# A change to a kernel

A Trainium2 kernel in raw Bass. Each change is traced through the code before it is run; then its result is given, and at the end why.

## The inputs

From the reference program:

~~~python
D_MODEL = 1024
BATCH = 1
SEQ = 256
DEPTH = 1
DEC_BATCH = 8
DEC_SEQ = 1
PAST_LEN = 2048
PAGE_SIZE = 128
D_CONV = D_MODEL // 2
CONV_GROUPS = 4
CONV_WIDTH = 3
D_REC = D_MODEL // 2
N_REC_HEADS = 4
HEAD_K = D_REC // N_REC_HEADS
HEAD_V = D_REC // N_REC_HEADS
D_MIX = D_CONV + D_REC
CHUNK = 64
N_META = 16
N_EXPERTS = 32
TOP_K = 4
D_FF = D_MODEL
SWIGLU_LIMIT = 7.0
SWIGLU_ALPHA = 1.702
EPS = 1e-5
SPLIT_SIZES = (D_CONV, D_CONV, D_CONV, D_REC, D_REC, D_REC, D_REC)
SPLIT_POINTS = tuple(int(p) for p in np.cumsum(SPLIT_SIZES)[:-1])
D_IN = sum(SPLIT_SIZES)
kernel_name = "hymba_conv_hgrn2_moe_step"
_drawn_inputs = setup_inputs
def setup_inputs(seed: int = 0) -> dict:
    key = jax.random.key(seed)
    ks = jax.random.split(key, 20)
    f32 = jnp.float32
    nrm = lambda k, shape, s: jax.random.normal(k, shape, f32) * s
    return {
        "x_prompt": nrm(ks[0], (BATCH, SEQ, D_MODEL), 1.0),
        "x_sample": nrm(ks[1], (DEC_BATCH, DEC_SEQ, D_MODEL), 1.0),
        "state_conv": nrm(ks[2], (DEPTH, DEC_BATCH, CONV_WIDTH - 1, D_CONV), 1.0),
        "state_rec": nrm(ks[3], (DEPTH, DEC_BATCH, N_REC_HEADS, HEAD_K, HEAD_V), 0.5),
        "meta_tokens": nrm(ks[4], (N_META, D_MODEL), 1.0),
        "norm_mix": 1.0 + nrm(ks[5], (DEPTH, D_MODEL), 0.02),
        "w_in": nrm(ks[6], (DEPTH, D_MODEL, D_IN), D_MODEL ** -0.5),
        "conv_w": nrm(ks[7], (DEPTH, CONV_WIDTH, D_CONV), CONV_WIDTH ** -0.5),
        "rec_lower_bound": nrm(ks[8], (DEPTH + 1, D_REC), 0.1),
        "rec_norm": 1.0 + nrm(ks[9], (DEPTH, D_REC), 0.02),
        "w_out": nrm(ks[10], (DEPTH, D_MIX, D_MODEL), D_MIX ** -0.5),
        "norm_ffn": 1.0 + nrm(ks[11], (DEPTH, D_MODEL), 0.02),
        "router_w": nrm(ks[12], (DEPTH, D_MODEL, N_EXPERTS), D_MODEL ** -0.5),
        "router_b": nrm(ks[13], (DEPTH, N_EXPERTS), 0.01),
        "expert_w1": nrm(ks[14], (DEPTH, N_EXPERTS, D_MODEL, 2 * D_FF), D_MODEL ** -0.5),
        "expert_b1": nrm(ks[15], (DEPTH, N_EXPERTS, 2 * D_FF), 0.01),
        "expert_w2": nrm(ks[16], (DEPTH, N_EXPERTS, D_FF, D_MODEL), D_FF ** -0.5),
        "expert_b2": nrm(ks[17], (DEPTH, N_EXPERTS, D_MODEL), 0.01),
        "norm_final": 1.0 + nrm(ks[18], (D_MODEL,), 0.02),
    }
def setup_inputs(seed=0):
    import zlib
    import numpy as np
    out = dict(_drawn_inputs(seed))
    spreads = {}
    factors = {'rec_norm': 2.934,
     'expert_b1': 8.0,
     'expert_b2': 8.0,
     'norm_final': 8.447,
     'router_b': 3.802}
    for name, (base, spread) in spreads.items():
        noise = np.random.default_rng([zlib.crc32(name.encode()), seed]).standard_normal(out[name].shape)
        drawn = base * np.exp(spread * noise) if base else spread * noise
        out[name] = __import__('jax').numpy.asarray(drawn.astype(out[name].dtype))
    for name, factor in factors.items():
        out[name] = (out[name] * factor).astype(out[name].dtype)
    return out
~~~

## The kernel

This version passes the check below. Parts that the changes do not touch are left out, as marked.

~~~python
import concourse.bass as bass
from concourse import mybir
from contextlib import ExitStack
F32 = mybir.dt.float32
BF16 = mybir.dt.bfloat16
U32 = mybir.dt.uint32
I32 = mybir.dt.int32
ALU = mybir.AluOpType
ACT = mybir.ActivationFunctionType
AX = mybir.AxisListType
P = 128
D = 1024
KT = D // P
HALF = D // 2
NS, NM, NP = 8, 16, 256
S0C, P0C = 0, NS + NM
TOK = NS + NM + NP
NT = NP + NS
HEADS = 4
E = 32
TOPK = 4
CAP = 64
PASSES = -(-NT // CAP)
LEVELS = 7
EPS = 1e-5
LIMIT = 7.0
ALPHA = 1.702
BG, CG, HV, QG, FX, IV, OG = range(7)
ORDER = [2, 0, 1]
TILE_COL = [P0C, P0C + P, 0]
TILE_ROWS = [P, P, NS + NM]
WIDE = [4 * P, 4 * P, P]
def bcast(ap, shape):
    return ap.to_broadcast(shape)
def build_step(nc, x_prompt, x_sample, state_conv, state_rec, meta_tokens, norm_mix, w_in, conv_w,
# ... lines 36 to 39 left out
    with ctx:
        def sem(name):
            return ctx.enter_context(nc.semaphore(name))
        w1r = ctx.enter_context(nc.sbuf_tensor("w1r", [P, 8, 2048], F32))
        w2r = ctx.enter_context(nc.sbuf_tensor("w2r", [P, 8, 2048], F32))
        ARENA = 20440 + 0
        mem = ctx.enter_context(nc.sbuf_tensor("mem", [P, ARENA], F32))
        top = [0]
        def take(n):
            a = top[0]
            top[0] += n
            assert top[0] <= ARENA, top[0]
            return mem[:, a:a + n]
# ... lines 53 to 68 left out
        qC = take(2 * 512)
# ... lines 70 to 79 left out
        def cut(ap, n):
            return ap.rearrange("p (a n) -> p a n", n=n)
        def from_(ap, n, at=0):
            return mem[:, ap.offset + at:ap.offset + at + n]
        spans3, blocks3 = cut(spans, P), cut(blocks, P)
        lb3, xT3, kk3, logf3, vtok3, sog3 = cut(lb2, 512), cut(xT, TOK), cut(kk, 512), cut(logf, 512), cut(vtok, 512), cut(sog, 512)
        qC3, kkC3, qS3, kS3, qhat3, srec3 = cut(qC, 512), cut(kkC, 512), cut(qS, 32), cut(kS, NS), cut(qhat, 512), cut(srec, 512)
        bx3, yT3, router3 = cut(bx, TOK), cut(yT, TOK), cut(router_sb, E)
# ... lines 88 to 108 left out
        ex3 = cut(hi[:, 0:1024], 512)
        wl3 = cut(hi[:, 1024:2048], 512)
        sc3 = cut(hi[:, 2048:3072], 512)
        vdiag = hi[:, 3072:4096]
        s0 = lo.rearrange("p (h b v) -> p h b v", h=HEADS, b=NS)
        ftmp3 = cut(yT[:, 0:1536], 512)
        lbtmp = yT[:, 1536:2048]
        v_heads = lb2[:, 512:1024]
        lb_s3 = cut(from_(ctmp, 2 * P), P)
        tail3 = cut(yT[:, 1120:2144], 512)
        fS3 = cut(lb2[:, 256:256 + HEADS * NS], NS)
        ssum = from_(kkC, 1024)
        hs_tmp = from_(qC, 512)[0:NS, :]
        crow = qhat[0:2 * NS, 0:512]
        ncrow = lb2[0:2 + 2 * NS, 512:1024]
        sogS, oS = lb2[:, 0:128], lb2[:, 128:256]
        h3 = cut(from_(kk, 3 * D), D)
        hn3 = cut(from_(vtok, 3 * D), D)
        hnT3 = cut(xT[:, 0:KT * NT], NT)
        gffn = qhat
        b2_sb = bx[0:E, 0:D]
        route = from_(spans, 2 * LEVELS * P)
        logits3 = cut(route[:, 0:96], E)
        top8 = cut(route[:, 96:120], 8)
        idx8 = cut(route[:, 120:144].bitcast(U32), 8)
# ... lines 134 to 146 left out
        ones = route[:, 800:800 + P]
        combT = route[0:E, 928:928 + NT]
        logitT = route[:, 1200:1200 + NT]
        eq_all = from_(qhat, 3 * TOPK * E).rearrange("p (i j e) -> p i j e", i=3, j=TOPK)
# ... lines 151 to 162 left out
        ps = ctx.enter_context(nc.psum_tensor("ps", [P, 8, 512], F32))
        psA = ps[:, 0:2, :].rearrange("p a n -> p (a n)")
        x_in = [sem(f"x_in{i}") for i in range(3)]
        gain_in, lb_in, crow_in, s0_in, const_in, xres_in, gffn_in, b2_in, gfin_in = [
            sem(n) for n in ("gain_in", "lb_in", "crow_in", "s0_in", "const_in", "xres_in",
                             "gffn_in", "b2_in", "gfin_in")]
# ... lines 169 to 191 left out
        state_ps, state_sb, o_ps, osq_sb, oss_sb, ortd_sb, yrec_sb, yT_ps, yTrec_sb, hs_sb = [
            sem(n) for n in ("state_ps", "state_sb", "o_ps", "osq_sb", "oss_sb", "ortd_sb", "yrec_sb", "yT_ps",
                             "yTrec_sb", "hs_sb")]
        vdiag_sb, outer_ps, snew_sb, os_ps, os_sb = [
            sem(n) for n in ("vdiag_sb", "outer_ps", "snew_sb", "os_ps", "os_sb")]
        mix_ps, h_sb, h_sq, hrstd_act, hn_sb, hnT_ps, hnT_act, hnT_dve, logit_ps = [
            sem(n) for n in ("mix_ps", "h_sb", "h_sq", "hrstd_act", "hn_sb", "hnT_ps", "hnT_act", "hnT_dve",
                             "logit_ps")]
# ... lines 200 to 205 left out
        w1_used, w2_used, b1_used, glu_sb, sig_sb, lin_sb, gl_sb, act_sb, actT_ps, actT_sb, y_sb = [
            sem(n) for n in ("w1_used", "w2_used", "b1_used", "glu_sb", "sig_sb", "lin_sb", "gl_sb", "act_sb",
                             "actT_ps", "actT_sb", "y_sb")]
        rows_ps, added, late_sb, fin_sum, fin_sb, route_const = [
            sem(n) for n in ("rows_ps", "added", "late_sb", "fin_sum", "fin_sb", "route_const")]
        STEPS = [(c, l) for c in range(2) for l in range(LEVELS + 1)]
        PIECES = []
# ... lines 213 to 222 left out
        PROJ = [(g, j) for j in range(4) for g in (BG, HV)] + [(CG, j) for j in range(4)]
        SCHEDULE = []
# ... lines 225 to 228 left out
        SCORES = [p for p in PIECES if p[0] in ("diag", "score")]
        def score_no(s):
            return SCORES.index(("score", s))
        def w_group(g):
            return w_in[0].rearrange("(t p) n -> p t n", p=P)[:, :, g * 512:(g + 1) * 512]
        def slots(ring, a):
            return ring[:, a:a + 2, :].rearrange("p a n -> p (a n)")
# ... lines 236 to 238 left out
        wout_sb = [cut(slots(w1r, 6), D), cut(slots(w2r, 0), D)]
        w1_v = expert_w1[0].rearrange("e (t p) n -> e t p n", p=P)
        w2_v = expert_w2[0].rearrange("e (r a p) n -> e r p a n", a=2, p=P)
        block = ctx.enter_context(nc.Block())
        def run_passes(eng, first, later):
            first(0)
            eng.wait_ge(max_sb, 1)
            most = eng.value_load(maxcount_i[0:1, 0:1], min_val=0, max_val=NT)
            with eng.If(most > CAP):
                with eng.Fori(1, PASSES) as c:
                    with eng.If(most > c * CAP):
                        later(c)
        def each_expert(eng, c, body, start=0):
            with eng.Fori(start, E // 2 - 1) as i:
                for k in range(2):
                    body(c, i, k, False)
            body(c, E // 2 - 1, 0, False)
            body(c, E // 2 - 1, 1, True)
        def num(c, i, k):
            return c * E + i * 2 + k
        def use(c, i):
            return c * (E // 2) + i
        @block.sync
        def _(sp):
# ... lines 263 to 271 left out
            sp.dma_start(w_sb[HV], w_group(HV)).then_inc(win_in[HV], 16)
            sp.wait_ge(xT_ps, KT)
            for h in range(HEADS):
                sp.dma_start(s0[:, h], state_rec[0, :, h].rearrange("b k v -> k b v")).then_inc(s0_in, 16)
# ... lines 276 to 278 left out
            sp.wait_ge(q_ps, HEADS)
            sp.dma_start(wout_sb[0], wout_v[:, 0:4, :]).then_inc(wout_in[0], 16)
            sp.wait_ge(iv_ps, 3)
            sp.dma_start(wout_sb[1], wout_v[:, 4:8, :]).then_inc(wout_in[1], 16)
            def load_w1(t, e):
                sp.dma_start(w1r[:, t, :], w1_v[e, t]).then_inc(w1_in[t], 16)
            def load_w2(k, r, e):
                sp.dma_start(cut(w2r[:, 4 * k + r, :], D), w2_v[e, r]).then_inc(w2_in[4 * k + r], 16)
            def load_b1(e):
                sp.dma_start(b1r, expert_b1[0, e:e + 1, :] if isinstance(e, int)
                             else expert_b1[0, bass.ds(e, 1), :]).then_inc(b1_in, 16)
            sp.wait_ge(og_ps, 3)
            load_w2(0, 2, 0)
# ... lines 292 to 323 left out
            def load(c, i, k, last):
                n = num(c, i, k)
                e = i * 2 + k
                sp.wait_ge(b1_used, n)
                load_b1(e)
                for t in range(8):
                    sp.wait_ge(w1_used, n * 8 - 7 + t)
                    load_w1(t, e)
                for r in range(4):
                    sp.wait_ge(w2_used, n * 4 - 7 + r)
                    load_w2(k, r, e)
            run_passes(sp, lambda c: each_expert(sp, c, load, start=1), lambda c: each_expert(sp, c, load))
            for i in range(2):
                sp.wait_ge(fin_sb, i + 1)
                sp.dma_start(y_prompt[0, i * P:(i + 1) * P, :], h3[:, i]).then_inc(out_done, 16)
            sp.wait_ge(fin_sb, 3)
            sp.dma_start(y_sample[:, 0, :], h3[0:NS, 2]).then_inc(out_done, 16)
            sp.wait_ge(conv_out, 32)
            sp.wait_ge(rec_out, 16)
            sp.wait_ge(out_done, 16 * 3)
        @block.gpsimd
        def _(pool):
            linked = [0]
            def link(ins):
                linked[0] += 1
                ins.then_inc(pool_link, 1)
                pool.wait_ge(pool_link, linked[0])
            def keep(ap, op, base, chan, pattern, fill=0.0):
                return pool.affine_select(out=ap, in_=ap, compare_op=op, fill=fill, base=base,
                                          pattern=pattern, channel_multiplier=chan)
# ... lines 354 to 394 left out
            for i in range(2):
                pool.dma_start(h3[:, i], x_prompt[0, i * P:(i + 1) * P, :]).then_inc(xres_in, 16)
            pool.dma_start(h3[0:NS, 2], x_sample[:, 0, :]).then_inc(xres_in, 16)
            pool.wait_ge(o_ps, 2)
            pool.dma_start(gffn, norm_ffn[0].unsqueeze(0).to_broadcast([P, D])).then_inc(gffn_in, 16)
            pool.wait_ge(nconv_sb, 1)
            pool.wait_ge(yconv_sb, 4)
            pool.dma_start(b2_sb, expert_b2[0]).then_inc(b2_in, 16)
            pool.wait_ge(ncrow_sb, 1)
            pool.dma_start(new_conv_prompt[0, 0], ncrow[0:2, :]).then_inc(conv_out, 16)
# ... lines 405 to 413 left out
            pool.memset(row_valid, 1.0)
            pool.memset(ones_b, 1.0)
            pool.memset(strict_b, 1.0)
            link(pool.memset(stack, 0.0))
            pool.affine_select(out=row_valid[:, 2:3], in_=row_valid[:, 2:3], compare_op=ALU.is_ge, fill=0.0,
                               base=NS - 1, pattern=[[0, 1]], channel_multiplier=-1)
            keep(strict_b, ALU.is_ge, -1, -1, [[1, P]])
            for g in range(4):
                last = keep(stack, ALU.not_equal, -32 * g, 1, [[-1, E]], 1.0)
                if g < 3:
                    link(last)
            last.then_inc(route_const, 1)
            pool.wait_ge(rows_ps, 3)
            pool.dma_start(gfin, norm_final.unsqueeze(0).to_broadcast([P, D])).then_inc(gfin_in, 16)
        @block.scalar
        def _(act):
            act.dma_start(gain_rows[0:8, :], norm_mix[0].rearrange("(t p) -> t p", p=P)).then_inc(gain_in, 16)
            act.dma_start(gain_rows[8:20, :], conv_w[0].rearrange("j (g p) -> (j g) p", p=P)).then_inc(gain_in, 16)
            act.dma_start(gain_rows[20:24, :], rec_norm[0].rearrange("(g p) -> g p", p=P)).then_inc(gain_in, 16)
            act.dma_start(crow, state_conv[0].rearrange("b i n -> (b i) n")).then_inc(crow_in, 16)
            act.dma_start(lb2, rec_lower_bound.rearrange("a n -> (a n)").unsqueeze(0).to_broadcast([P, D]))\
                .then_inc(lb_in, 16)
            act.wait_ge(ident_sb, 1)
            act.activation(small[:, 110:111], small[:, 111:112], ACT.Square)
            for i in range(3):
                r = TILE_ROWS[i]
                act.wait_ge(x_in[i], 32 if i == 2 else 16)
                last = act.activation(xn3[0:r, i], x3[0:r, i], ACT.Square, accum_out=ssq[0:r, i:i + 1])
                last.then_inc(x_sq, 1)
# ... lines 443 to 449 left out
            act.wait_ge(gains_sb, 1)
            for t in range(0, KT, 2):
                act.wait_ge(xT_ps, t + 1)
                act.activation(xT3[:, t], ps[:, t, 0:TOK], ACT.Copy, scale=gmix[:, t:t + 1]).then_inc(xT_act, 1)
            act.wait_ge(lb_sub, 1)
            act.activation(lb2, lb2, ACT.Exp).then_inc(lb_exp, 1)
# ... lines 456 to 462 left out
            for i in range(3):
                act.wait_ge(iv_ps, i + 1)
                act.activation(vtok3[:, i, 0:WIDE[i]], ps[:, 5 + i, 0:WIDE[i]], ACT.Copy).then_inc(v_sb, 1)
            for h in range(HEADS):
                act.wait_ge(q_ps, h + 1)
                act.activation(qC3.rearrange("p c (h t) -> p c h t", h=HEADS)[:, :, h],
                               ps[:, h % 2, P0C:TOK].rearrange("p (c t) -> p c t", c=2), ACT.Copy)
                act.activation(qS3[:, h], ps[:, h % 2, 0:32], ACT.Copy).then_inc(q_sb, 1)
            for i in range(2):
                act.wait_ge(og_ps, i + 1)
# ... lines 473 to 476 left out
            for i in range(2):
                act.wait_ge(kkT_ps, i + 1)
                act.activation(kkC3[:, i], ps[:, i, :], ACT.Copy).then_inc(kkT_sb, 1)
            act.wait_ge(kkT_ps, 3)
            act.activation(kS3, ps[:, 5, 0:P].rearrange("p (h b) -> p h b", h=HEADS)[:, :, 0:NS],
                           ACT.Copy).then_inc(kkT_sb, 1)
            tails = 0
            for what, a in SCHEDULE:
                if what == "proj" and a[0] == BG:
                    j = a[1]
                    act.wait_ge(bg_ps, j + 1)
                    if j:
                        act.wait_ge(bx_sb, j)
                    act.activation(ctmp, ps[:, 5, 0:TOK], ACT.Copy).then_inc(bg_sb, 1)
                if what == "span":
                    act.wait_ge(span_ps, a + 1)
# ... lines 493 to 499 left out
                        act.wait_ge(khat_sb, tails - 2)
                    act.activation(tail3[:, tails % 2, 0:WIDE[a]], ps[:, 4, 0:WIDE[a]], ACT.Exp)\
                        .then_inc(tail_exp, 1)
            for c in range(2):
                act.wait_ge(o_ps, c + 1)
                act.activation(ex3[:, c], ps[:, c, :], ACT.Square).then_inc(osq_sb, 1)
            act.wait_ge(os_sb, 1)
            act.activation(tail3[:, 0, 0:P], oS, ACT.Square, accum_out=ossq[:, 8:9]).then_inc(osq_sb, 1)
            act.wait_ge(oss_sb, 2)
            act.wait_ge(osq_sb, 3)
            act.activation(orstd, ossq, ACT.Sqrt, bias=eps_col, scale=1.0 / P).then_inc(ortd_sb, 1)
            act.wait_ge(mix_ps, 1)
            act.activation(hs_tmp, ps[32:32 + NS, 2, :], ACT.Copy).then_inc(hs_sb, 1)
            for n, i in enumerate(ORDER):
                r = [P, P, NS][i]
                act.wait_ge(h_sb, n + 1)
                act.activation(hn3[0:r, i], h3[0:r, i], ACT.Square, accum_out=hssq[0:r, i:i + 1]).then_inc(h_sq, 1)
                act.wait_ge(h_sq, n + 1)
                act.activation(hrstd[0:r, i:i + 1], hssq[0:r, i:i + 1], ACT.Sqrt, bias=eps_col[0:r],
                               scale=1.0 / D).then_inc(hrstd_act, 1)
            act.wait_ge(hnT_ps, 1)
            act.activation(hnT3[:, :, 2 * P:NT], ps[:, 3, 0:KT * NS].rearrange("p (t b) -> p t b", t=KT), ACT.Copy)
            for i in range(2):
                act.wait_ge(hnT_ps, i + 2)
                act.activation(hnT3[:, 0:4, i * P:(i + 1) * P],
                               ps[:, (0, 6)[i], :].rearrange("p (t b) -> p t b", t=4), ACT.Copy).then_inc(hnT_act, 1)
            act.wait_ge(logitT_ps, 1)
            act.activation(logitT, ps[:, 2, 0:NT], ACT.Copy).then_inc(logitT_sb, 1)
            act.wait_ge(gate_sub, 1)
            act.activation(gate4, gate4, ACT.Exp).then_inc(gate_exp, 1)
            def copy_xg(n):
                act.wait_ge(xg_ps, n + 1)
                act.activation(xg, ps[:, 2, :], ACT.Copy).then_inc(xg_sb, 1)
            def copy_xgT(n):
                act.wait_ge(xgT_ps, n + 1)
                act.activation(xgT3.rearrange("p (a q) s -> p q a s", a=2),
                               ps[:, 2, :].rearrange("p (q a s) -> p q a s", q=4, a=2), ACT.Copy)\
                    .then_inc(xgT_sb, 1)
            def expert(c, i, k, last):
                n = num(c, i, k)
                act.wait_ge(glu_sb, n + 1)
                act.activation(sig, glu, ACT.Sigmoid, scale=ALPHA).then_inc(sig_sb, 1)
                act.wait_ge(ohgT_ps, n + 1)
                act.activation(ohgT, ps[:, 3, 0:NT], ACT.Copy).then_inc(ohgT_sb, 1)
                if not last:
                    copy_xg(n + 1)
                act.wait_ge(actT_ps, n + 1)
                act.activation(actT3, ps[:, 4, :].rearrange("p (c s) -> p c s", c=4), ACT.Copy)\
                    .then_inc(actT_sb, 1)
                if not last:
                    copy_xgT(n + 1)
                act.wait_ge(w2_used, n * 4 + 4)
                act.activation(ysb, ps[:, 3, :], ACT.Copy).then_inc(y_sb, 1)
            def first_pass(c):
                act.wait_ge(conv_out, 32)
                copy_xg(0)
                act.wait_ge(combT_ps, 1)
                act.activation(combT, ps[0:E, 5, 0:NT], ACT.Copy).then_inc(combT_sb, 1)
                copy_xgT(0)
                each_expert(act, c, expert)
            def later_pass(c):
                copy_xg(c * E)
                copy_xgT(c * E)
                each_expert(act, c, expert)
            run_passes(act, first_pass, later_pass)
            act.wait_ge(fin_sum, 1)
            act.activation(late0, late[CAP:CAP + NS, :], ACT.Copy).then_inc(late_sb, 1)
            for i in range(3):
                r = [P, P, NS][i]
                if i == 2:
                    act.wait_ge(fin_sum, 2)
                act.activation(fsq[0:r], h3[0:r, i], ACT.Square, accum_out=fssq[0:r, i:i + 1]).then_inc(h_sq, 1)
                act.wait_ge(h_sq, 3 + i + 1)
                act.activation(frstd[0:r, i:i + 1], fssq[0:r, i:i + 1], ACT.Sqrt, bias=eps_col[0:r],
                               scale=1.0 / D).then_inc(hrstd_act, 1)
        @block.vector
        def _(dve):
            linked = [0]
            def link(ins):
                linked[0] += 1
                ins.then_inc(dve_link, 1)
                dve.wait_ge(dve_link, linked[0])
# ... lines 582 to 591 left out
            for i in range(3):
                r = TILE_ROWS[i]
                dve.wait_ge(rstd_x, i + 1)
                link(dve.reciprocal(rstd[0:r, i:i + 1], rstd[0:r, i:i + 1]))
                dve.tensor_scalar(xn3[0:r, i], x3[0:r, i], rstd[0:r, i:i + 1], None, ALU.mult).then_inc(xn_sb, 1)
            dve.wait_ge(lb_in, 16)
            link(dve.tensor_tensor(lbtmp, lb3[:, 0], lb3[:, 1], ALU.max))
# ... lines 599 to 745 left out
            for c in range(2):
                by_head = lambda ap: ap.rearrange("p (h v) -> p h v", h=HEADS)
                link(dve.tensor_tensor(by_head(ex3[:, c]), by_head(ps[:, c, :]),
                                       bcast(orstd[:, 4 * c:4 * c + 4].unsqueeze(2), [P, HEADS, P]), ALU.mult))
                dve.tensor_tensor(sog3[:, c], ex3[:, c], sog3[:, c], ALU.mult).then_inc(yrec_sb, 1)
            dve.scalar_tensor_tensor(oS, oS, orstd[:, 8:9], sogS, ALU.mult, ALU.mult).then_inc(yrec_sb, 1)
            for c in range(2):
                dve.wait_ge(yT_ps, c + 1)
                at = TILE_COL[c]
                dve.tensor_tensor(yT3[:, 4:8, at:at + P],
                                  ps[:, (3, 0)[c], :].rearrange("p (h t) -> p h t", h=HEADS),
                                  bcast(grec.unsqueeze(2), [P, HEADS, P]), ALU.mult).then_inc(yTrec_sb, 1)
            dve.wait_ge(yT_ps, 3)
            dve.tensor_tensor(yT3[:, 4:8, 0:NS], ps[:, 1, 0:P].rearrange("p (h b) -> p h b", b=32)[:, :, 0:NS],
                              bcast(grec.unsqueeze(2), [P, HEADS, NS]), ALU.mult).then_inc(yTrec_sb, 1)
            dve.wait_ge(xres_in, 48)
            dve.wait_ge(gffn_in, 16)
            for n, i in enumerate(ORDER):
                r = [P, P, NS][i]
                dve.wait_ge(mix_ps, n + 1)
                if i < 2:
                    b = (6, 4)[i]
                    dve.tensor_tensor(h3[:, i], h3[:, i], ps[:, b:b + 2, :].rearrange("p a n -> p (a n)"),
                                      ALU.add).then_inc(h_sb, 1)
                else:
                    dve.tensor_tensor(h3[0:NS, 2, 0:HALF], h3[0:NS, 2, 0:HALF], ps[0:NS, 2, :], ALU.add)
                    dve.wait_ge(hs_sb, 1)
                    dve.tensor_tensor(h3[0:NS, 2, HALF:D], h3[0:NS, 2, HALF:D], hs_tmp, ALU.add).then_inc(h_sb, 1)
                dve.wait_ge(hrstd_act, n + 1)
                link(dve.reciprocal(hrstd[0:r, i:i + 1], hrstd[0:r, i:i + 1]))
                dve.scalar_tensor_tensor(hn3[0:r, i], h3[0:r, i], hrstd[0:r, i:i + 1], gffn[0:r],
                                         ALU.mult, ALU.mult).then_inc(hn_sb, 1)
            for i in range(2):
                dve.wait_ge(hnT_ps, i + 2)
                dve.tensor_copy(hnT3[:, 4:8, i * P:(i + 1) * P],
                                ps[:, (1, 7)[i], :].rearrange("p (t b) -> p t b", t=4)).then_inc(hnT_dve, 1)
            dve.wait_ge(route_const, 1)
            dve.wait_ge(logit_ps, 3)
            dve.tensor_copy(logits3[:, 0:2], ps[:, 7, 0:2 * E].rearrange("p (i e) -> p i e", e=E))
            link(dve.tensor_copy(logits3[0:NS, 2], ps[0:NS, 7, 2 * E:3 * E]))
# ... lines 786 to 807 left out
            link(dve.scalar_tensor_tensor(posm3, pos, 1.0, member3, ALU.add, ALU.mult))
            link(dve.tensor_scalar(posm3, posm3, -1.0, None, ALU.add))
            def one_hots(n, k, e):
                col = bass.ds(e, 1)
                dve.tensor_tensor(oh4[:, k], bcast(posm3[:, :, col], [P, 3, CAP]),
                                  bcast(iota64.unsqueeze(1), [P, 3, CAP]), ALU.is_equal).then_inc(oh_sb, 1)
                dve.wait_ge(oh_sb, n + 1)
                for half in range(2):
                    last = dve.tensor_tensor(ohg4[:, k, :, CAP * half:CAP * half + CAP], oh4[:, k],
                                             bcast(comb3[:, :, col], [P, 3, CAP]), ALU.mult)
                last.then_inc(ohg_sb, 1)
            def add_rows(nth):
                dve.wait_ge(rows_ps, nth * 3 + 1)
                dve.tensor_tensor(h3[:, 0], h3[:, 0], ps[:, 6:8, :].rearrange("p a n -> p (a n)"), ALU.add)\
                    .then_inc(added, 1)
                dve.wait_ge(rows_ps, nth * 3 + 2)
                dve.tensor_tensor(h3[:, 1], h3[:, 1], ps[:, 4:6, :].rearrange("p a n -> p (a n)"), ALU.add)\
                    .then_inc(added, 1)
                dve.wait_ge(rows_ps, nth * 3 + 3)
                dve.tensor_tensor(h3[0:NS, 2, 0:HALF], h3[0:NS, 2, 0:HALF], ps[0:NS, 3, :], ALU.add)
                dve.tensor_tensor(late[CAP:CAP + NS, :], late[CAP:CAP + NS, :], ps[CAP:CAP + NS, 3, :], ALU.add)\
                    .then_inc(added, 1)
            def expert(c, i, k, last, adds=None):
                n = num(c, i, k)
                if not last:
                    if adds != "biases":
                        dve.wait_ge(ohgT_ps, n)
                    one_hots(n + 1, 1 - k, i * 2 + k + 1)
                if adds != "none":
                    add_rows(n)
                dve.wait_ge(w1_used, n * 8 + 8)
                dve.tensor_scalar(glu, psA[:, 0:D:2], LIMIT, None, ALU.min).then_inc(glu_sb, 1)
                dve.tensor_scalar(lin, psA[:, 1:D:2], -LIMIT, LIMIT, ALU.max, ALU.min).then_inc(lin_sb, 1)
                dve.wait_ge(lin_sb, n + 1)
                dve.scalar_tensor_tensor(lin, lin, 1.0, glu, ALU.add, ALU.mult).then_inc(gl_sb, 1)
                dve.wait_ge(gl_sb, n + 1)
                dve.wait_ge(sig_sb, n + 1)
                dve.tensor_tensor(act, lin, sig, ALU.mult).then_inc(act_sb, 1)
            def first_pass(c):
                dve.wait_ge(rec_out, 16)
                one_hots(0, 0, 0)
                link(dve.tensor_reduce(maxcount, ps[:, 6, 3 * E:4 * E], AX.X, ALU.max))
                dve.tensor_copy(maxcount_i, maxcount).then_inc(max_sb, 1)
                link(dve.memset(late[CAP:CAP + NS, :], 0.0))
                expert(c, 0, 0, False, adds="biases")
                expert(c, 0, 1, False)
                each_expert(dve, c, expert, start=1)
                add_rows(E)
            def later_pass(c):
                dve.wait_ge(ohgT_ps, c * E)
                dve.tensor_scalar(posm3, posm3, -float(CAP), None, ALU.add).then_inc(pos_moved, 1)
                dve.wait_ge(pos_moved, c)
                one_hots(c * E, 0, 0)
                expert(c, 0, 0, False, adds="none")
                expert(c, 0, 1, False)
                each_expert(dve, c, expert, start=1)
                add_rows(c * E + E)
            run_passes(dve, first_pass, later_pass)
            dve.memset(small[:, 91:92], 0.0).then_inc(fin_sum, 1)
            dve.wait_ge(late_sb, 1)
            dve.tensor_tensor(h3[0:NS, 2, HALF:D], h3[0:NS, 2, HALF:D], late0, ALU.add).then_inc(fin_sum, 1)
            dve.wait_ge(gfin_in, 16)
            for i in range(3):
                r = [P, P, NS][i]
                dve.wait_ge(hrstd_act, 3 + i + 1)
                link(dve.reciprocal(frstd[0:r, i:i + 1], frstd[0:r, i:i + 1]))
                dve.scalar_tensor_tensor(h3[0:r, i], h3[0:r, i], frstd[0:r, i:i + 1], gfin[0:r],
                                         ALU.mult, ALU.mult).then_inc(fin_sb, 1)
        @block.tensor
        def _(pe):
            mm = pe.matmul
            pe.wait_ge(ident_sb, 1)
            pe.wait_ge(gain_in, 48)
# ... lines 881 to 886 left out
            for i in range(3):
# ... lines 888 to 891 left out
                for t in range(KT):
                    r, at = TILE_ROWS[i], TILE_COL[i]
                    last = pe.transpose(ps[:, t, at:at + r], xn3[0:r, i, t * P:(t + 1) * P], ident[0:r, 0:r])
                    if i == 2:
                        last.then_inc(xT_ps, 1)
            def rows_of(g, i, bank, done, first=False):
                at = TILE_COL[i]
                for t in range(KT):
                    if first:
                        pe.wait_ge((xT_act, xT_dve)[t % 2], max(t // 2 + 1, 2 - t % 2))
                    last = mm(ps[:, bank, :], xT3[:, t, at:at + P], w_sb[g][:, t, :],
                              start=(t == 0), stop=(t == KT - 1))
                last.then_inc(done, 1)
            def stacked(g, bank, done):
                for t in range(KT):
                    for h in range(HEADS):
                        last = mm(ps[32 * h:32 * h + 32, bank, 0:P], xT3[:, t, 0:32],
                                  w_sb[g][:, t, h * P:(h + 1) * P], start=(t == 0), stop=(t == KT - 1))
                last.then_inc(done, 1)
            def columns_of(g, j, bank, done):
                pe.wait_ge(win_in[g], 16)
                for t in range(KT):
                    last = mm(ps[:, bank, 0:TOK], w_sb[g][:, t, j * P:(j + 1) * P], xT3[:, t, :],
                              start=(t == 0), stop=(t == KT - 1))
                last.then_inc(done, 1)
# ... lines 917 to 946 left out
            for what, a in SCHEDULE:
                if what == "proj":
                    g, j = a
                    bank, done, used = {BG: (5, bg_ps, bg_sb), HV: (6, hv_ps, bx_sb), CG: (7, cg_ps, yconv_sb)}[g]
                    pe.wait_ge(*((used, j) if j else (kkT_sb, 3)))
                    columns_of(g, j, bank, done)
                if what == "span":
# ... lines 954 to 1009 left out
            def recur(c):
                pe.wait_ge(state_sb, c + 1)
                for h in range(HEADS):
                    at = slice(h * P, (h + 1) * P)
                    mm(ps[:, c, at], sc3[:, c, at], vtok3[:, c, at], start=True, stop=False)
                    last = mm(ps[:, c, at], qhat3[:, c, at], srec3[:, c, at], start=False, stop=True)
                last.then_inc(o_ps, 1)
            pe.wait_ge(score_sb, len(SCORES))
            pe.wait_ge(snew_sb, 2 * HEADS)
            for h in range(HEADS):
                for n in range(2):
                    last = mm(ps[32 * h:32 * h + 32, 2 + n, :], qS3[:, h],
                              s0[:, h].rearrange("p b v -> p (b v)")[:, n * 512:(n + 1) * 512],
                              start=True, stop=True)
# ... lines 1024 to 1030 left out
            last.then_inc(ncrow_ps, 1)
            def mix(i, first):
                for n in range(2):
                    for t in range(4):
                        k = t if first else 4 + t
                        last = mm(ps[:, (6, 4)[i] + n, :], yT3[:, k, TILE_COL[i]:TILE_COL[i] + P],
                                  wout_sb[k // 4][:, t, n * 512:(n + 1) * 512], start=(k == 0), stop=(k == KT - 1))
                return last
            def mix_samples(first):
                for t in range(4):
                    for n in range(2):
                        k = t if first else 4 + t
                        last = mm(ps[32 * n:32 * n + NS, 2, :], yT3[:, k, 0:NS],
                                  wout_sb[k // 4][:, t, n * 512:(n + 1) * 512], start=(k == 0), stop=(k == KT - 1))
                return last
            pe.wait_ge(wout_in[0], 16)
            pe.wait_ge(state_sb, 3)
            mix(0, True).then_inc(mixc_ps, 1)
            pe.wait_ge(ncrow_sb, 1)
            mix(1, True).then_inc(mixc_ps, 1)
            pe.wait_ge(os_sb, 1)
            mix_samples(True).then_inc(mixc_ps, 1)
            for c in range(2):
                pe.wait_ge(yrec_sb, c + 1)
                for h in range(HEADS):
                    last = pe.transpose(ps[:, (3, 0)[c], h * P:(h + 1) * P], sog3[:, c, h * P:(h + 1) * P], ident)
# ... lines 1057 to 1060 left out
            pe.wait_ge(yTrec_sb, 3)
            mix_samples(False).then_inc(mix_ps, 1)
            mix(0, False).then_inc(mix_ps, 1)
            def turn_rows(n, i, bank):
                r = [P, P, NS][i]
                out = ps[:, bank:bank + 2, :].rearrange("p a n -> p (a n)")
                pe.wait_ge(hn_sb, n + 1)
                for t in range(KT):
                    last = pe.transpose(out[:, t * r:(t + 1) * r], hn3[0:r, i, t * P:(t + 1) * P], ident[0:r, 0:r])
                last.then_inc(hnT_ps, 1)
            turn_rows(0, 2, 3)
            mix(1, False).then_inc(mix_ps, 1)
            turn_rows(1, 0, 0)
            turn_rows(2, 1, 6)
# ... lines 1075 to 1078 left out
            order = [(0, 0), (1, 0), (0, 1), (1, 1)]
            def bias(half, n2):
                col = half * D + n2 * 512
                return mm(psA[64 * half:64 * half + 64, n2 * 512:(n2 + 1) * 512], ones[0:1, 0:CAP],
                          b1r[:, col:col + 512], start=True, stop=False)
            def biases(n):
                pe.wait_ge(b1_in, n * 16 + 16)
                for half, n2 in order:
                    last = bias(half, n2)
                last.then_inc(b1_used, 1)
# ... lines 1089 to 1093 left out
            for i in range(3):
                r = [P, P, NS][i]
                out = ps[0:r, 7, i * E:(i + 1) * E]
                mm(out, ones[0:1, 0:r], rbrow, start=True, stop=False)
                mm(out, logitT[:, i * P:i * P + r], stack, start=False, stop=True).then_inc(logit_ps, 1)
            biases(0)
            pe.wait_ge(member_sb, 1)
            for i in range(3):
                for m in range(i + 1):
                    mm(ps[:, 6, i * E:(i + 1) * E], strict_b if m == i else ones_b, member_b3[:, m],
                       start=(m == 0), stop=(m == i))
            for m in range(3):
                last = mm(ps[:, 6, 3 * E:4 * E], ones_b, member_b3[:, m], start=(m == 0), stop=(m == 2))
            last.then_inc(pos_ps, 1)
            def pick(n, k):
                pe.wait_ge(oh_sb, n + 1)
                for i in range(3):
                    r = [P, P, NS][i]
                    for half in range(2):
                        last = mm(ps[64 * half:64 * half + 64, 2, :], oh4[0:r, k, i],
                                  hn3[0:r, i, half * HALF:(half + 1) * HALF], start=(i == 0), stop=(i == 2))
                last.then_inc(xg_ps, 1)
            def turn(n):
                pe.wait_ge(xg_sb, n + 1)
                for q in range(4):
                    last = pe.transpose(ps[:, 2, q * P:(q + 1) * P], xg[:, q * P:(q + 1) * P], ident)
                last.then_inc(xgT_ps, 1)
            def expert(c, i, k, last, adds=None):
                n = num(c, i, k)
                pe.wait_ge(xgT_sb, n + 1)
                for t in range(KT):
                    pe.wait_ge(w1_in[t], n * 16 + 16)
                    for half, n2 in order:
                        col = half * D + n2 * 512
                        done = mm(psA[64 * half:64 * half + 64, n2 * 512:(n2 + 1) * 512],
                                  xgT3[:, t], w1r[:, t, col:col + 512], start=False, stop=(t == KT - 1))
                    done.then_inc(w1_used, 1)
                    if t < 3 and adds != "none":
                        if adds == "biases":
                            rows(0, t, lambda half: combT, lambda half: b2_sb[:, half * HALF:(half + 1) * HALF])
                        else:
                            y_rows(n, t)
                pe.wait_ge(ohg_sb, n + 1)
                pe.wait_ge(added, n * 3 + 3)
                for m in range(3):
                    r = [P, P, NS][m]
                    done = pe.transpose(ps[:, 3, m * P:m * P + r], ohg4[0:r, k, m], ident[0:r, 0:r])
                done.then_inc(ohgT_ps, 1)
                if not last:
                    pick(n + 1, 1 - k)
                pe.wait_ge(act_sb, n + 1)
                for q in range(4):
                    done = pe.transpose(ps[:, 4, q * P:(q + 1) * P], act[:, q * P:(q + 1) * P], ident)
                done.then_inc(actT_ps, 1)
                pe.wait_ge(actT_sb, n + 1)
                pe.wait_ge(ohgT_sb, n + 1)
                if not last:
                    pe.wait_ge(b1_in, n * 16 + 32)
                for t in range(KT):
                    if t % 2 == 0:
                        pe.wait_ge(w2_in[4 * k + t // 2], use(c, i) * 16 + 16)
                    for half in range(2):
                        col = (t % 2) * D + half * HALF
                        done = mm(ps[64 * half:64 * half + 64, 3, :],
                                  actT3[:, t % 4, 64 * (t // 4):64 * (t // 4) + 64],
                                  w2r[:, 4 * k + t // 2, col:col + HALF], start=(t == 0), stop=(t == KT - 1))
                    if t % 2:
                        done.then_inc(w2_used, 1)
                    if t < 4 and not last:
                        done = bias(*order[t])
                        if t == 3:
                            done.then_inc(b1_used, 1)
                if not last:
                    turn(n + 1)
            def rows(nth, m, left, right):
                r = [P, P, NS][m]
                out = [ps[:, 6:8, :], ps[:, 4:6, :]][m] if m < 2 else None
                for half in range(2):
                    to = out[:, half] if m < 2 else ps[CAP * half:CAP * half + NS, 3, :]
                    last = mm(to, left(half)[:, m * P:m * P + r], right(half), start=True, stop=True)
                last.then_inc(rows_ps, 1)
            def y_rows(nth, m):
                if m == 0:
                    pe.wait_ge(y_sb, nth)
                    pe.wait_ge(added, nth * 3 - 2)
                if m == 1:
                    pe.wait_ge(added, nth * 3)
                rows(nth, m, lambda half: ohgT[64 * half:64 * half + 64], lambda half: ysb[64 * half:64 * half + 64])
            def rows_after(nth):
                for m in range(3):
                    y_rows(nth, m)
            def first_pass(c):
                pick(0, 0)
                pe.wait_ge(comb_sb, 1)
                for i in range(3):
                    r = [P, P, NS][i]
                    last = pe.transpose(ps[0:E, 5, i * P:i * P + r], comb3[0:r, i], ident[0:r, 0:r])
                last.then_inc(combT_ps, 1)
                turn(0)
                pe.wait_ge(b2_in, 16)
                pe.wait_ge(combT_sb, 1)
                pe.wait_ge(max_sb, 1)
                expert(c, 0, 0, False, adds="biases")
                expert(c, 0, 1, False)
                each_expert(pe, c, expert, start=1)
                rows_after(E)
            def later_pass(c):
                pick(c * E, 0)
                turn(c * E)
                biases(c * E)
                expert(c, 0, 0, False, adds="none")
                expert(c, 0, 1, False)
                each_expert(pe, c, expert, start=1)
                rows_after(c * E + E)
            run_passes(pe, first_pass, later_pass)
INPUTS = ["x_prompt", "x_sample", "state_conv", "state_rec", "meta_tokens", "norm_mix", "w_in", "conv_w",
          "rec_lower_bound", "rec_norm", "w_out", "norm_ffn", "router_w", "router_b", "expert_w1", "expert_b1",
          "expert_w2", "expert_b2", "norm_final"]
OUTPUT_SHAPES = [(1, NP, D), (NS, 1, D), (1, 1, 2, HALF), (1, 1, HEADS, P, P), (1, NS, 2, HALF),
                 (1, NS, HEADS, P, P)]
def kernel(**inputs):
    import numpy as np
    import concourse.bacc as bacc
    from concourse.bass_utils import run_bass_kernel_spmd
    nc = bacc.Bacc("TRN2", target_bir_lowering=False, num_devices=1)
    arrays, args = {}, []
    for name in INPUTS:
        a = np.ascontiguousarray(inputs[name])
        arrays[f"in_{name}"] = a
        args.append(nc.dram_tensor(f"in_{name}", a.shape, mybir.dt.from_np(a.dtype), kind="ExternalInput").ap())
    for i, shape in enumerate(OUTPUT_SHAPES):
        args.append(nc.dram_tensor(f"out_{i}", shape, F32, kind="ExternalOutput").ap())
# ... lines 1226 to 1229 left out
~~~

## The check

Each version is built for the chip and then run in the instruction-level simulator with its race detector on. The run must end, and the outputs must be finite and agree with the reference within bounds. A version can fail by a data race, a semaphore race, a deadlock, NaN or inf, wrong values, a read of memory that it has not written, or a refusal by the build. The simulator fills memory that was never written with NaN and refuses most reads of bytes that still belong to an earlier tile.

## Change 1, to the kernel above

~~~diff
--- before.py
+++ after.py
@@ -118,7 +118,7 @@
         tail3 = cut(yT[:, 1120:2144], 512)
         fS3 = cut(lb2[:, 256:256 + HEADS * NS], NS)
         ssum = from_(kkC, 1024)
-        hs_tmp = from_(qC, 512)[0:NS, :]
+        hs_parts = [from_(qC, 512, 512 * g)[0:NS, :] for g in range(3)]
         crow = qhat[0:2 * NS, 0:512]
         ncrow = lb2[0:2 + 2 * NS, 512:1024]
         sogS, oS = lb2[:, 0:128], lb2[:, 128:256]
@@ -423,7 +423,7 @@
                 if g < 3:
                     link(last)
             last.then_inc(route_const, 1)
-            pool.wait_ge(rows_ps, 3)
+            pool.wait_ge(rows_ps, 6)
             pool.dma_start(gfin, norm_final.unsqueeze(0).to_broadcast([P, D])).then_inc(gfin_in, 16)
         @block.scalar
         def _(act):
@@ -509,7 +509,8 @@
             act.wait_ge(osq_sb, 3)
             act.activation(orstd, ossq, ACT.Sqrt, bias=eps_col, scale=1.0 / P).then_inc(ortd_sb, 1)
             act.wait_ge(mix_ps, 1)
-            act.activation(hs_tmp, ps[32:32 + NS, 2, :], ACT.Copy).then_inc(hs_sb, 1)
+            for g in range(1, 4):
+                act.activation(hs_parts[g - 1], ps[32 * g:32 * g + NS, 2, :], ACT.Copy).then_inc(hs_sb, 1)
             for n, i in enumerate(ORDER):
                 r = [P, P, NS][i]
                 act.wait_ge(h_sb, n + 1)
@@ -553,9 +554,9 @@
             def first_pass(c):
                 act.wait_ge(conv_out, 32)
                 copy_xg(0)
+                copy_xgT(0)
                 act.wait_ge(combT_ps, 1)
                 act.activation(combT, ps[0:E, 5, 0:NT], ACT.Copy).then_inc(combT_sb, 1)
-                copy_xgT(0)
                 each_expert(act, c, expert)
             def later_pass(c):
                 copy_xg(c * E)
@@ -768,9 +769,13 @@
                     dve.tensor_tensor(h3[:, i], h3[:, i], ps[:, b:b + 2, :].rearrange("p a n -> p (a n)"),
                                       ALU.add).then_inc(h_sb, 1)
                 else:
-                    dve.tensor_tensor(h3[0:NS, 2, 0:HALF], h3[0:NS, 2, 0:HALF], ps[0:NS, 2, :], ALU.add)
+                    left, right = h3[0:NS, 2, 0:HALF], h3[0:NS, 2, HALF:D]
+                    dve.tensor_tensor(left, left, ps[0:NS, 2, :], ALU.add)
                     dve.wait_ge(hs_sb, 1)
-                    dve.tensor_tensor(h3[0:NS, 2, HALF:D], h3[0:NS, 2, HALF:D], hs_tmp, ALU.add).then_inc(h_sb, 1)
+                    link(dve.tensor_tensor(right, right, hs_parts[0], ALU.add))
+                    dve.wait_ge(hs_sb, 3)
+                    dve.tensor_tensor(left, left, hs_parts[1], ALU.add)
+                    dve.tensor_tensor(right, right, hs_parts[2], ALU.add).then_inc(h_sb, 1)
                 dve.wait_ge(hrstd_act, n + 1)
                 link(dve.reciprocal(hrstd[0:r, i:i + 1], hrstd[0:r, i:i + 1]))
                 dve.scalar_tensor_tensor(hn3[0:r, i], h3[0:r, i], hrstd[0:r, i:i + 1], gffn[0:r],
@@ -827,14 +832,18 @@
                 dve.tensor_tensor(h3[0:NS, 2, 0:HALF], h3[0:NS, 2, 0:HALF], ps[0:NS, 3, :], ALU.add)
                 dve.tensor_tensor(late[CAP:CAP + NS, :], late[CAP:CAP + NS, :], ps[CAP:CAP + NS, 3, :], ALU.add)\
                     .then_inc(added, 1)
-            def expert(c, i, k, last, adds=None):
+            def expert(c, i, k, last, adds="before"):
                 n = num(c, i, k)
                 if not last:
-                    if adds != "biases":
+                    if adds != "first":
                         dve.wait_ge(ohgT_ps, n)
                     one_hots(n + 1, 1 - k, i * 2 + k + 1)
-                if adds != "none":
+                if adds == "before":
                     add_rows(n)
+                if adds == "two":
+                    add_rows(0)
+                    dve.wait_ge(added, 3)
+                    add_rows(1)
                 dve.wait_ge(w1_used, n * 8 + 8)
                 dve.tensor_scalar(glu, psA[:, 0:D:2], LIMIT, None, ALU.min).then_inc(glu_sb, 1)
                 dve.tensor_scalar(lin, psA[:, 1:D:2], -LIMIT, LIMIT, ALU.max, ALU.min).then_inc(lin_sb, 1)
@@ -849,8 +858,8 @@
                 link(dve.tensor_reduce(maxcount, ps[:, 6, 3 * E:4 * E], AX.X, ALU.max))
                 dve.tensor_copy(maxcount_i, maxcount).then_inc(max_sb, 1)
                 link(dve.memset(late[CAP:CAP + NS, :], 0.0))
-                expert(c, 0, 0, False, adds="biases")
-                expert(c, 0, 1, False)
+                expert(c, 0, 0, False, adds="first")
+                expert(c, 0, 1, False, adds="two")
                 each_expert(dve, c, expert, start=1)
                 add_rows(E)
             def later_pass(c):
@@ -1040,8 +1049,9 @@
                 for t in range(4):
                     for n in range(2):
                         k = t if first else 4 + t
-                        last = mm(ps[32 * n:32 * n + NS, 2, :], yT3[:, k, 0:NS],
-                                  wout_sb[k // 4][:, t, n * 512:(n + 1) * 512], start=(k == 0), stop=(k == KT - 1))
+                        at = 64 * (t % 2) + 32 * n
+                        last = mm(ps[at:at + NS, 2, :], yT3[:, k, 0:NS],
+                                  wout_sb[k // 4][:, t, n * 512:(n + 1) * 512], start=(k < 2), stop=(k >= KT - 2))
                 return last
             pe.wait_ge(wout_in[0], 16)
             pe.wait_ge(state_sb, 3)
@@ -1118,7 +1128,7 @@
                 for q in range(4):
                     last = pe.transpose(ps[:, 2, q * P:(q + 1) * P], xg[:, q * P:(q + 1) * P], ident)
                 last.then_inc(xgT_ps, 1)
-            def expert(c, i, k, last, adds=None):
+            def expert(c, i, k, last, adds="before"):
                 n = num(c, i, k)
                 pe.wait_ge(xgT_sb, n + 1)
                 for t in range(KT):
@@ -1128,13 +1138,17 @@
                         done = mm(psA[64 * half:64 * half + 64, n2 * 512:(n2 + 1) * 512],
                                   xgT3[:, t], w1r[:, t, col:col + 512], start=False, stop=(t == KT - 1))
                     done.then_inc(w1_used, 1)
-                    if t < 3 and adds != "none":
-                        if adds == "biases":
-                            rows(0, t, lambda half: combT, lambda half: b2_sb[:, half * HALF:(half + 1) * HALF])
-                        else:
-                            y_rows(n, t)
+                    if t < 3 and adds == "before":
+                        y_rows(n, t, n)
+                    if t < 3 and adds == "two":
+                        y_rows(0, t, n)
+                    if 3 <= t < 6 and adds == "two":
+                        if t == 3:
+                            pe.wait_ge(added, 3)
+                        rows(1, t - 3, lambda half: combT, lambda half: b2_sb[:, half * HALF:(half + 1) * HALF])
                 pe.wait_ge(ohg_sb, n + 1)
-                pe.wait_ge(added, n * 3 + 3)
+                if adds != "first":
+                    pe.wait_ge(added, n * 3 + 3)
                 for m in range(3):
                     r = [P, P, NS][m]
                     done = pe.transpose(ps[:, 3, m * P:m * P + r], ohg4[0:r, k, m], ident[0:r, 0:r])
@@ -1172,29 +1186,33 @@
                     to = out[:, half] if m < 2 else ps[CAP * half:CAP * half + NS, 3, :]
                     last = mm(to, left(half)[:, m * P:m * P + r], right(half), start=True, stop=True)
                 last.then_inc(rows_ps, 1)
-            def y_rows(nth, m):
+            def y_rows(nth, m, before):
                 if m == 0:
-                    pe.wait_ge(y_sb, nth)
-                    pe.wait_ge(added, nth * 3 - 2)
-                if m == 1:
-                    pe.wait_ge(added, nth * 3)
+                    pe.wait_ge(y_sb, before)
+                if adds_before(nth):
+                    if m == 0:
+                        pe.wait_ge(added, nth * 3 - 2)
+                    if m == 1:
+                        pe.wait_ge(added, nth * 3)
                 rows(nth, m, lambda half: ohgT[64 * half:64 * half + 64], lambda half: ysb[64 * half:64 * half + 64])
+            def adds_before(nth):
+                return not isinstance(nth, int) or nth > 0
             def rows_after(nth):
                 for m in range(3):
-                    y_rows(nth, m)
+                    y_rows(nth, m, nth)
             def first_pass(c):
                 pick(0, 0)
+                turn(0)
                 pe.wait_ge(comb_sb, 1)
                 for i in range(3):
                     r = [P, P, NS][i]
                     last = pe.transpose(ps[0:E, 5, i * P:i * P + r], comb3[0:r, i], ident[0:r, 0:r])
                 last.then_inc(combT_ps, 1)
-                turn(0)
+                expert(c, 0, 0, False, adds="first")
                 pe.wait_ge(b2_in, 16)
                 pe.wait_ge(combT_sb, 1)
                 pe.wait_ge(max_sb, 1)
-                expert(c, 0, 0, False, adds="biases")
-                expert(c, 0, 1, False)
+                expert(c, 0, 1, False, adds="two")
                 each_expert(pe, c, expert, start=1)
                 rows_after(E)
             def later_pass(c):
~~~

### Trace

1. Hunks in order.
   - `hs_tmp` becomes three `hs_parts`, at `qC` offsets 0, 512 and 1024, rows 0:8.
   - The pool's wait before the `gfin` load goes from `rows_ps` 3 to 6.
   - ACT makes three copies out of bank 2 (partitions 32, 64, 96), so `hs_sb` reaches 3.
   - ACT copies xgT(0) before `combT`.
   - The DVE adds four partial sums into `h3[0:NS, 2]`.
   - DVE `expert` gets the modes "before", "first", "two" and "none"; "two" runs `add_rows(0)`, waits `added` 3, then runs `add_rows(1)`.
   - `mix_samples` spreads over four quadrants of bank 2.
   - PE `expert` adds nothing in expert 0; expert 1 does expert 0's y rows at t=0..2 and the bias rows at t=3..5.
   - `y_rows` gains `before` and skips its `added` waits for nth=0.
   - PE `first_pass` turns before the combT transposes and moves the b2, combT and max waits behind expert 0.

2. `mix_samples`: `at = 64 * (t % 2) + 32 * n`, with `start=(k < 2), stop=(k >= KT - 2)`. The first call gives k=0 to partitions 0 and 32 with start, k=1 to 64 and 96 with start, then k=2 to 0 and 32, and k=3 to 64 and 96, without start. The second call has k=4..7, with 6 and 7 stopping. Even k for column half n lies at 32n, odd k at 64+32n. Could one start clear another's bits? The Trainium skill's PSUM page makes the zero region the bank times the quadrants written; 8 rows at a multiple of 32 are one quadrant, and each gets one start. Between the calls the PE writes banks 3, 0 and 1 (1 partly left out: kernel). Four complete partial sums result.

3. Are quadrants 2 and 3 of bank 2 free at the first call? The qS3 product wrote all four quadrants of banks 2 and 3. `pe.wait_ge(os_sb, 1)` precedes `mix_samples(True)`; by its name it follows the reduction to `oS`, though its increment is left out (partly left out: kernel). Nothing printed reads those rows later.

4. Recombination. Part 0 is partition 32 (right half, even k), part 1 is 64 (left, odd), part 2 is 96 (right, odd). The DVE adds bank row 0 to `left`, part 0 to `right`, part 1 to `left`, part 2 to `right`: correct. Is read-after-write held? Each second add follows `link(dve.tensor_tensor(right, right, hs_parts[0], ALU.add))`, whose wait covers that add and, on a strictly FIFO engine, the first `left` add before it. `dve.wait_ge(hs_sb, 3)` covers parts 1 and 2. `h_sb` sits on the last add, with the other half's add ahead of it in the same queue. ACT reads quadrants 1 to 3 while the DVE reads quadrant 0; different quadrants do not collide.

5. Where do `hs_parts` land? `qC = take(2 * 512)` holds parts 0 and 1. Part 2 begins at its end, in the next take, which is left out (partly left out: kernel). The view order `qC3, kkC3` suggests `kkC`, whose alias `ssum` would be finished by `mix_ps`, but this is not printed. `take` itself does not bound `from_`, yet `mem` continues there. Writes come before reads under the same name. If `hn3` reaches `qC`, its sample rows are written only after `h_sb` 1, when the parts have been read.

6. Who overwrites bank 2 next? The logit product comes after `turn_rows`, which waits `hn_sb`; that is behind `hs_sb` 3 in DVE order. So all three ACT reads are finished.

7. First-pass startup. PE: `pick(0, 0)`, `turn(0)` (waits `xg_sb` 1), combT transposes into bank 5, then expert 0, which waits `xgT_sb` 1. ACT: copy_xg(0), copy_xgT(0), combT copy, then experts. Each wait is met by an earlier instruction of the other queue, so there is no cycle. Bank 2 is overwritten only after `xg_sb`. Bank 5's last contents, mix(1), were taken by the DVE before hn existed for tile 1.

8. Expert 0, "first". The PE skips the `added` wait and transposes ohg into bank 3. Is bank 3 free? Its last printed content is hnT of the samples, copied by ACT ahead of the `hnT_act` copies; the logits and routing depend on it. The DVE does one_hots(1, 1, 1), then waits `w1_used` 8 without adds; the PE supplies 8 without needing any add. Then actT goes to bank 4, y to bank 3, and ACT raises `y_sb` to 1.

9. Expert 1, "two", n=1. t=0: `y_rows(0, 0, 1)` waits `y_sb` 1 and writes banks 6 and 7. Was maxcount read from bank 6? `pe.wait_ge(max_sb, 1)` closes this. t=1: banks 4 and 5; bank 4 was copied under `actT_sb` 1, bank 5 under `combT_sb` 1. t=2: bank 3, already copied under `y_sb` 1. `rows_ps` is 3. The DVE, after one_hots(2, 0, 2) (needs `ohgT_ps` 1, met), runs `add_rows(0)` on rows_ps 1, 2, 3, so `added` is 3.
   At t=3 the PE waits `added` 3 and writes the bias rows; `rows_ps` goes to 6. `add_rows(1)` waits 4, 5, 6 and `added` reaches 6. The PE's `added, n * 3 + 3` is 6 before bank 3 is reused. No circular wait.

10. Between the two add rounds, the DVE rereads `h3` and `late`. `dve.wait_ge(added, 3)` comes after the last add of round one, and the unmarked `h3[0:NS, 2]` add precedes that in FIFO order.

11. Middle and last trips. Expert 2: `y_rows(2, 0, 2)` waits `y_sb` 2, `added` 4, then 6 at m=1; `add_rows(2)` waits rows_ps 7..9. Expert 31: `added` 94, 96, total 96. `rows_after(32)` brings 99. Later pass, c=1: n=32 in "none" waits `added` 99, already reached. `adds_before` returns True for loop expressions and for 32, False only for the literal 0.

12. ohgT and ysb of expert 0 are consumed by expert 1's t=0..2 rows; ACT rewrites ohgT only after `ohgT_ps` 2, which the PE issues after those matmuls, and matmuls complete in program order.

13. `combT` and `b2_sb` now live through expert 0 to t=5 of expert 1. Does expert 0 write them? `combT` is route[0:E, 928:1192], clear of `logitT` at 1200 and `ones` ending at 928; `b2_sb` is in `bx`. The addresses of glu, sig, lin, act, actT, ysb, ohgT, xg and xgT are left out (partly left out: kernel), so overlap can be neither shown nor excluded. The gfin load, which may reuse one of those areas, moved to `rows_ps` 6, the end of the bias rows, which fits the longer lifetime.

14. Weighing. Every printed count, bank and order closes. The riskiest new access is the late bias product in expert 1; `pe.wait_ge(added, 3)`, `combT_sb`, `b2_in` and the gfin wait of 6 order it. The residual risk lies in unprinted addresses: part 2's home, and what expert 0 writes near `combT` or `bx`. No printed line leads to a failure, so a pass is forecast.

Verdict before the run: it passes the check (chance of passing: 77 in 100).

### Result

The version passed the check.

## Why change 1 passed

A near version failed with a data race:

~~~text
RaceCondition: Single-core race (core 0)
READ(mem) without proper synchronization with prior op WRITE(mem) that updates gfin_in to 16, but this READ only waited on gfin_in >= 0. The prior op is SDMA packets on SWDGE queue 0 (qPoolDynamic) engines 0,1,2,3,4,5,6,7,8,9,10,11,12,13,14,15 (#7 on engine 0).
Prior Instruction I-886 :  PL DMACopy wait:S[rows_ps]>=3 out=[dt.float32@mem_set+16376:[[20440, 128], [1, 1024]]] in=[dt.float32@in_norm_final_set:[[0, 128], [1, 1024]]] queue=qPoolDynamic mode=Copy oob_is_err=True cce_op=AluOpType.bypass single_packet=False ant_dge_precooked=False  update:S[gfin_in]+=16
[cut]
~~~

From that version to this one:

~~~diff
--- before.py
+++ after.py
@@ -424,5 +424,5 @@
                     link(last)
             last.then_inc(route_const, 1)
-            pool.wait_ge(rows_ps, 3)
+            pool.wait_ge(rows_ps, 6)
             pool.dma_start(gfin, norm_final.unsqueeze(0).to_broadcast([P, D])).then_inc(gfin_in, 16)
         @block.scalar
~~~

The change keeps `combT` and `b2_sb` in use longer. In the starting kernel expert 0 issued the bias rows, so `rows_ps` 3 meant that those matmuls had completed. Now expert 1 first issues `y_rows(0, t, n)` at t=0..2, which brings `rows_ps` to 3, and the bias rows only at t=3..5, which bring it to 6.

The `gfin` load overwrites an area whose address is in a left-out line. `pool.wait_ge(rows_ps, 6)` holds it until the last bias matmul, `rows(1, t - 3, ...)` with t=5, has completed. The final norm still waits `gfin_in` 16.

The near version differs only in that count. Its message names Pool DMA I-886, waiting `S[rows_ps]>=3`, writing 1024 floats per partition at `mem_set+16376`, and a READ that had waited only `gfin_in >= 0`. The reading instruction is not printed; likely it is a bias-row matmul reading `b2_sb`, which is `bx[0:E, 0:D]`, also 1024 wide. The rule comes from the message: a read must be ordered with a DMA write to the same bytes. With a count of 3 the load could start while expert 1 still had the bias rows to do.

On a chip. No chip run of this version is shown, and a pass in the simulator leaves that open.

The trace in hindsight. Step 13 decided it: it tied the move from 3 to 6 to "the end of the bias rows, which fits the longer lifetime", and step 9's counts (3, then 6) bear that out. The near run confirms that a wait of 3 is too early.

Step 6 is incomplete rather than false: `hs_sb` 3 is waited by the DVE before the sample `hn_sb`, as it says.

Step 11 has one false pair of counts: in expert 31 `y_rows` has nth=31 and waits `added` 91 and then 93, while 94 and 96 are the waits of `rows_after(32)`; its totals of 96 and 99 are right. 

Steps 2, 3, 5 and 13 rested partly on left-out lines; steps 3 and 5 on names. The pass settles, for the simulator, that the third `hs_parts` slice does no harm where it lies and that expert 0 does not spoil `combT` or `b2_sb`.

To carry over. When a change moves the last reader of a buffer behind other work that increments the same semaphore, recount every wait that guards a later overwrite of that buffer, DMA loads on other queues included.
